# A change to a kernel

A Trainium2 kernel in raw Bass. Each change is traced through the code before it is run; then its result is given, and at the end why.

## The inputs

From the reference program:

~~~python
D_MODEL = 1024
BATCH = 1
SEQ = 512
DEPTH = 1
DEC_BATCH = 8
DEC_SEQ = 1
PAST_LEN = 4096
PAGE_SIZE = 128
HEAD_DIM = 64
N_HEADS_TOTAL = D_MODEL // HEAD_DIM
N_ATT_HEADS = N_HEADS_TOTAL // 2
N_RWKV_HEADS = N_HEADS_TOTAL - N_ATT_HEADS
ATT_WIDTH = N_ATT_HEADS * HEAD_DIM
RWKV_WIDTH = N_RWKV_HEADS * HEAD_DIM
DIL_PATTERNS = ((128, 1), (512, 4), (2048, 16))
MAX_WIN = max(w for w, _ in DIL_PATTERNS)
Q_BLOCK = 128
DECAY_LORA = max(32, int(round(1.8 * D_MODEL ** 0.5 / 32.0)) * 32)
AAA_LORA = max(32, int(round(1.8 * D_MODEL ** 0.5 / 32.0)) * 32)
GATE_LORA = max(32, int(round(0.6 * D_MODEL ** 0.8 / 32.0)) * 32)
D_FF = 256 * int(round(8 * D_MODEL / 3 / 256))
CONV_W = 3
LN_EPS = 1e-5
GN_EPS = 64e-5
ALPHA = (2.0 * DEPTH) ** 0.25
BETA = (8.0 * DEPTH) ** -0.25
RW_SPLITS = (RWKV_WIDTH, 2 * RWKV_WIDTH, 3 * RWKV_WIDTH, 3 * RWKV_WIDTH + DECAY_LORA, 3 * RWKV_WIDTH + DECAY_LORA + AAA_LORA)
IN_COLS = 3 * ATT_WIDTH + RW_COLS
~~~

The reference program's inputs, by name, type and shape:

~~~text
x_prompt: float32 [1, 512, 1024]
x_sample: float32 [8, 1, 1024]
cache_k_win: float32 [1, 8, 2048, 8, 64]
cache_v_win: float32 [1, 8, 2048, 8, 64]
state_shift: float32 [1, 8, 1024]
state_wkv: float32 [1, 8, 8, 64, 64]
state_conv: float32 [1, 8, 2, 2816]
w_in: float32 [1, 1024, 3360]
mu_shift: float32 [1, 1824]
w0: float32 [1, 512]
w_lora_up: float32 [1, 64, 512]
a0: float32 [1, 512]
a_lora_up: float32 [1, 64, 512]
g_lora_up: float32 [1, 160, 512]
k_k: float32 [1, 512]
k_a: float32 [1, 512]
r_k: float32 [1, 8, 64]
gn_w: float32 [1, 512]
gn_b: float32 [1, 512]
w_out: float32 [1, 1024, 1024]
ln1_g: float32 [1, 1024]
ln1_b: float32 [1, 1024]
w_ffn_in: float32 [1, 1024, 5632]
conv_w: float32 [1, 3, 2816]
conv_b: float32 [1, 2816]
w_ffn_out: float32 [1, 2816, 1024]
ln2_g: float32 [1, 1024]
ln2_b: float32 [1, 1024]
~~~

## The kernel

This version passes the check below. Parts that the changes do not touch are left out, as marked.

~~~python
import math
from contextlib import ExitStack
import numpy as np
import concourse.bass as bass
from concourse import mybir
F32 = mybir.dt.float32
F32R = mybir.dt.float32r
ALU = mybir.AluOpType
ACT = mybir.ActivationFunctionType
AX = mybir.AxisListType.X
P = 128
D = 1024
T = 512
B = 8
HD = 64
H = 8
AW = H * HD
# ... lines 18 to 22 left out
TB = T // P
CC = AW // P
XC = T + 2 * B
# ... lines 26 to 45 left out
J_V, J_K, J_KK, J_R = (3 + i * CC for i in range(4))
N_RW = N_IN - N_ATT
# ... lines 48 to 62 left out
NKV = 3
# ... lines 64 to 69 left out
CH = 64
NCH = T // CH
NLEV = 6
# ... lines 73 to 88 left out
def place(j):
    kind = (j - 3) // CC
    return j if j < 3 else (J_R, J_K, J_V)[kind] + (j - 3) % CC
def shape_constants():
    i = np.arange(P)
    c = {}
    c["ident"] = np.eye(P, dtype=np.float32)
    c["head_sum"] = (i[:, None] // HD == i[None, :] // HD).astype(np.float32)
    c["centre"] = c["ident"] - c["head_sum"] / HD
    c["ones32"] = np.ones((P, 32), np.float32)
    c["hsel"] = (np.arange(32)[None, :] == i[:, None] // HD).astype(np.float32) / HD
    g4 = np.arange(4)
    c["gsel"] = (i[:, None, None] == 32 * g4[None, :, None] + i[None, None, :] // HD).astype(np.float32)
    c["lsel"] = np.tile((i[:, None, None] == 32 * g4[None, :, None]).astype(np.float32), (1, 1, P))
    k, t = i % CH, np.arange(CH)
    lev = np.zeros((P, NLEV + 1, CH), np.float32)
    for l in range(NLEV):
        row, at = k[:, None] >> l, t[None, :] >> l
        if l == 0:
            row, at = at, row
        lev[:, l] = (row % 2 == 1) & (at == row - 1)
# ... lines 110 to 116 stand in the diff
    c["abias"] = np.where(n > 0, np.log(np.maximum(n, 1)) - slope[:, None, None] * dist, NEG).astype(np.float32)
    far = np.full((NSB, P), -1)
    far[0] = P - i
    far[1, :96] = 512 - 4 * i[:96]
    far[1, 96] = 0
    far[2, :96] = 2048 - 16 * i[:96]
    m = (far <= 128) * 1 + ((far % 4 == 0) & (far <= 512)) * 1 + (far % 16 == 0) * 1
    sb = np.where(far >= 0, np.log(np.maximum(m, 1)) - slope[:, None, None] * far, NEG)
    c["sbias"] = np.tile(sb.reshape(H, NSB * P), (B, 1)).astype(np.float32)
    r = i - 40 * (i // 32)
    c["own_head"] = ((r[:, None] == np.arange(AW)[None, :] // HD) & (r[:, None] < H)).astype(np.float32)
    row = np.arange(32)
    c["ksel"] = (row[None, None, :] == 2 * np.arange(CC)[None, :, None] + (i // HD)[:, None, None]).astype(np.float32)
    c["bsel"] = ((i % 32)[:, None, None] == 2 * np.arange(CC)[None, :, None] + (i // HD)[None, None, :])\
        .astype(np.float32).reshape(P, AW)
    c["quad"] = (i[:, None] // 32 == np.arange(4)).astype(np.float32)
    return c
def layer(nc, a):
    perm = ExitStack()
    def sem(name):
        return perm.enter_context(nc.semaphore(name))
    def sb(stack, name, shape, dt=F32):
        return stack.enter_context(nc.sbuf_tensor(name, shape, dt))
    def gap(stack, name, floats):
        sb(stack, "gap_" + name, [P, floats])
    banks = perm.enter_context(nc.psum_tensor("banks", [P, 8, 512], F32))
# ... lines 143 to 170 left out
    level = sb(mixer, "level", [P, NLEV + 1, CH])
    causal = sb(mixer, "causal", [P, 4 * CH])
    rw = sb(mixer, "rw", [P, N_RW + CC, XC])
# ... lines 174 to 176 left out
    aa = sb(mixer, "aa", [P, CC, XC])
    carry = sb(mixer, "carry", [P, (NCH + 1) * CC * HD])
    cum = carry[:, 0:CC * NCH * (CH + 1)].rearrange("p (c n t) -> p c n t", c=CC, n=NCH)
    st = carry[:, :].rearrange("p (n k) -> p n k", n=NCH + 1)
    refs = sb(mixer, "refs", [P, CC, NCH])
    dec = sb(mixer, "dec", [P, CC, NCH])
# ... lines 183 to 203 left out
    pb2 = ExitStack()
# ... lines 205 to 210 left out
    kv = sb(pb2, "kv", [P, NKV * NSB * AW])
    vt = sb(pb2, "vt", [P, TB, AW])
# ... lines 213 to 215 left out
    qs = sb(pb2, "qs", [P, 2, AW])
    srow = sb(pb2, "srow", [P, 3 * AW])
    sown = srow[:, 0:2 * AW].rearrange("p (g n) -> p g n", g=2)
    sscore = sb(pb2, "sscore", [P, NSB, B * H])
    sprob = sb(pb2, "sprob", [P, NSB, B * H])
    ssoft = qs[0:B * H, 0, 0:NSB * P]
# ... lines 222 to 231 stand in the diff
    nwu = sb(pb2, "nwu", [P, H, 2 * HD])
    mt = sb(pb2, "mt", [P, 2, CC * HD])
    nv = sb(pb2, "nv", [P, 2, CC * HD])
    snew = sb(pb2, "snew", [P, CC * HD])
    gate_up = sb(pb2, "gate_up", [P, 2, AW])
    gsel = sb(pb2, "gsel", [P, 4, P])
    gsq = sb(pb2, "gsq", [P, AW])
    gyc = sb(pb2, "gyc", [P, AW])
    gsb = sb(pb2, "gsb", [P, AW])
    yrow = sb(pb2, "yrow", [B, AW])
    pb2.close()
# ... lines 243 to 246 left out
    gap(pc, "tail", (NLEV + 1) * CH + 4 * CH + P - 34 * FT)
# ... lines 248 to 277 left out
    kv_landed = [sem(f"kv_landed{i}") for i in range(NKV)]
# ... lines 279 to 340 left out
    bo_done = sem("bo_done")
# ... lines 342 to 351 left out
    y_rows_ps = sem("y_rows_ps")
    y_dec = sem("y_dec")
    vt_ps = sem("vt_ps")
    vt_done = sem("vt_done")
    bt_ps = sem("bt_ps")
# ... lines 357 to 362 stand in the diff
    p_ps = sem("p_ps")
    p_done = sem("p_done")
    d_ps = sem("d_ps")
    d_done = sem("d_done")
    b1_ps = sem("b1_ps")
    b1_done = sem("b1_done")
    wu_ps = sem("wu_ps")
    wu_done = sem("wu_done")
# ... lines 371 to 373 left out
    nv_done = sem("nv_done")
    y0_done = sem("y0_done")
    ch_ps = sem("ch_ps")
    st_done = sem("st_done")
    yi_ps = sem("yi_ps")
    yi_done = sem("yi_done")
# ... lines 380 to 419 left out
        def own(signal):
            count[signal.name] = count.get(signal.name, 0) + 1
            engine.wait_ge(signal, count[signal.name])
# ... lines 423 to 429 left out
        return buf[:, 0:CC * w].rearrange("p (c t) -> p c t", c=CC)
    def unit_of(x, u):
        return x[:, :, u * P:(u + 1) * P] if u < TB else x[:, :, T + 1:XC:2]
    def mixed(x, u):
# ... lines 434 to 439 stand in the diff
            n = KT if s < N_IN else k_tiles(s - N_IN)
            if s >= 2:
                sp.wait_ge(w_hi_ready, s - 1)
                if s - 2 < N_IN:
# ... lines 444 to 447 left out
        def bias(h):
            if h >= 2:
                sp.wait_ge(a_biased, H * (h // 2))
            sp.dma_start(abias[:, h % 2, :], a["abias"][h]).then_inc(b_landed[h % 2], 16)
        def keys_of(b):
            r = b % NKV
            if b >= NKV:
                sp.wait_ge(s_red, b - NKV + 1)
# ... lines 456 to 461 left out
        def query(b):
            if b >= 2:
                sp.wait_ge(s_prod, b - 1)
            sp.dma_start(qs[:, b % 2, :], a["q_rows"][b:b + 1, :].broadcast_to([P, AW])).then_inc(q_landed[b % 2], 16)
# ... lines 466 to 560 left out
        sp.wait_ge(st_done, NCH)
        sp.dma_start(a["wkv_out"], st[:, NCH, :]).then_inc(outs, 16)
# ... lines 563 to 576 left out
    def _(pool):
        own = settled(pool)
# ... lines 579 to 590 left out
        def products(b):
            r = b % NKV
            pool.wait_ge(kv_landed[r], 64 * (b // NKV + 1))
# ... lines 594 to 617 left out
        def gate_parts(u):
# ... lines 619 to 624 left out
            pool.tensor_tensor(unit(gw_gate[:, u % 2, 0, :], u), unit(gsb, u),
                               par[:, C_GW:C_GW + CC].unsqueeze(2).broadcast_to([P, CC, w]), ALU.mult).then_inc(gn_g, 1)
# ... lines 627 to 630 left out
        def odd_low(half, i):
# ... lines 632 to 634 left out
            pool.tensor_tensor(x1_lo[:, x, span(half)], z[:, x, span(half)], x1_hi[:, x, span(half)].bitcast(F32),
                               ALU.subtract).then_inc(ln_lo_odd, 1)
# ... lines 637 to 656 left out
    def _(ac):
        own = settled(ac)
        def w_high(s):
# ... lines 660 to 662 left out
            ac.activation(w_hi[:, s % 2, :], w_raw[:, s % 2, :], ACT.Copy).then_inc(w_hi_ready, 1)
            own(w_hi_ready)
        def late_high(l):
# ... lines 666 to 677 left out
            ac.activation(w_at(l)[0][:, 0:n * P], w_raw[:, s % 2, 0:n * P], ACT.Copy).then_inc(w_hi_ready, 1)
# ... lines 679 to 682 left out
        for k in range(KT):
            ac.wait_ge(x_landed[k], 16)
            ac.activation(x_hi[:, k, :], att[:, k, :], ACT.Copy).then_inc(x_hi_ready, 1)
            own(x_hi_ready)
        def evac(s, half):
# ... lines 688 to 704 left out
            ac.activation(out, banks[:, (2 * s + half) % 3, 0:XH], ACT.Copy).then_inc(in_copied, 1)
# ... lines 706 to 718 left out
        def pt_copy(u):
# ... lines 720 to 724 left out
            ac.activation(pt[:, u % 2, 0:n], banks[:, 4 - u % 2, 0:n], ACT.Copy).then_inc(a_pt, 1)
            own(a_pt)
        def att_mix(c):
            ac.wait_ge(a_pv, TB * (c + 1))
            ac.activation(mixa_hi[:, c, 0:T], banks[:, 5, :], ACT.Copy).then_inc(a_mix_hi, 1)
# ... lines 730 to 736 left out
        def key_square(c):
# ... lines 738 to 740 left out
            ac.activation(ksq[:, c % 2, :], rw[:, J_KK + c, :], ACT.Square).then_inc(n_sq, 1)
            own(n_sq)
        def decays(c):
# ... lines 744 to 748 left out
            for i, sign in enumerate((-DEC, DEC)):
                ac.activation(edec[:, i, :, :], cum[:, c, :, :], ACT.Exp, scale=sign).then_inc(edec_done, 1)
                own(edec_done)
        for s in range(N_IN + 1):
# ... lines 753 to 756 left out
            if s == 1:
                ac.wait_ge(rw_ready, 1)
                ac.activation(rw[0:64, J_WA, :], rw[0:64, J_WA, :], ACT.Tanh).then_inc(lo_act, 1)
# ... lines 760 to 785 left out
        def rows_copy(i):
            ac.wait_ge(s_rows_ps, i + 1)
            ac.activation(srow[0:B, i * AW:(i + 1) * AW], banks[0:B, 7, :], ACT.Copy).then_inc(s_rows, 1)
            own(s_rows)
        def vt_copy(tb):
            ac.wait_ge(vt_ps, tb + 1)
            ac.activation(vt[:, tb, :], banks[:, 6, :], ACT.Copy).then_inc(vt_done, 1)
            own(vt_done)
        def x0_copy(n):
# ... lines 795 to 801 stand in the diff
            ac.activation(rhs2[:, :, HD:2 * HD], banks[:, 2, :].rearrange("p (h v) -> p h v", h=H), ACT.Copy)\
                .then_inc(b1_done, 1)
            own(b1_done)
        def wu_copy(n):
            for g, b in enumerate((3, 6)):
                ac.wait_ge(wu_ps, 2 * n + g + 1)
                ac.activation(nwu[:, 4 * g:4 * g + 4, :], banks[:, b, :].rearrange("p (h v) -> p h v", h=4),
                              ACT.Copy, scale=-1.0).then_inc(wu_done, 1)
                own(wu_done)
# ... lines 811 to 817 stand in the diff
                ac.activation(yy[:, :, q * CH:(q + 1) * CH],
                              banks[:, b, 256:512].rearrange("p (c t) -> p c t", c=CC), ACT.Copy)\
                    .then_inc(y0_done, 1)
                own(y0_done)
        def token_copy(n):
            for i in range(3):
                ac.wait_ge(bt_ps, 3 * n + i + 1)
                if i < 2:
                    ac.activation((atok if i == 0 else ktok)[:, :], banks[:, 6, :], ACT.Copy).then_inc(bt_done, 1)
                else:
                    ac.activation(rhs2[:, :, 0:HD], banks[:, 6, :].rearrange("p (h k) -> p h k", h=H), ACT.Copy)\
                        .then_inc(bt_done, 1)
                own(bt_done)
        ac.wait_ge(ga_done, 1)
        ac.activation(gath[:, :, 1, :], gath[:, :, 1, :], ACT.Exp, scale=-DEC).then_inc(ga_exp, 1)
        own(ga_exp)
        ac.wait_ge(ends_in, 2 * CC)
        ac.activation(dec[:, :, :], dec[:, :, :], ACT.Exp, scale=DEC).then_inc(ends_done, 1)
# ... lines 836 to 843 left out
        ac.activation(sixr[:, :], banks[0:6 * B, 7, :], ACT.Copy).then_inc(ga_row, 1)
# ... lines 845 to 847 left out
        for c in range(CC):
            ac.wait_ge(bo_done, c + 1)
            ac.activation(rw[:, J_V + c, :], rw[:, J_V + c, :], ACT.Identity, bias=col(C_GB + c)).then_inc(vb_done, 1)
            own(vb_done)
        ac.wait_ge(att_left, 16)
# ... lines 853 to 864 stand in the diff
                    own(s_prob)
                if n == TB - 1:
                    ac.activation(rw[:, J_G:J_G + 2, :], rw[:, J_G:J_G + 2, :], ACT.Sigmoid).then_inc(lo_act, 1)
                    own(lo_act)
# ... lines 869 to 872 left out
        def gate_copy(u):
# ... lines 874 to 877 left out
            ac.activation(gsb[:, 0:w], banks[:, 5, 0:w], ACT.Copy).then_inc(gn_gs, 1)
# ... lines 879 to 893 left out
        def gn_high(u):
            ac.wait_ge(gn_o, u + 1)
            ac.activation(mixed(mixb_hi, u), unit(gyc, u), ACT.Copy).then_inc(gn_hi, 1)
# ... lines 897 to 944 left out
        def ln_root(half):
            ac.wait_ge(n_sum, SQ_L + KT // 2 * (half + 1))
            ac.activation(lst[:, 1, :], banks[:, (3, 7)[half], Q:2 * Q], ACT.Sqrt,
                          bias=col(C_EPS), scale=1.0 / D).then_inc(n_root, 1)
# ... lines 949 to 967 left out
        for f in range(FT):
# ... lines 969 to 986 left out
            ac.activation(h_hi[:, f, :], hh[:, :], ACT.Copy).then_inc(h_hi_ready, 1)
# ... lines 988 to 1019 left out
    def _(ve):
        own = settled(ve)
        chain = [0]
        def link(ins):
            chain[0] += 1
            ins.then_inc(dve, 1)
            ve.wait_ge(dve, chain[0])
        def tt(out, a0, a1, op):
            return ve.tensor_tensor(out, a0, a1, op)
        def stt(out, a0, s, a1, op0, op1):
            return ve.scalar_tensor_tensor(out, a0, s, a1, op0, op1)
        def w_low(s):
            ve.wait_ge(w_hi_ready, s + 1)
            tt(w_lo[:, s % 2, :], w_raw[:, s % 2, :], w_hi[:, s % 2, :].bitcast(F32), ALU.subtract).then_inc(w_lo_ready, 1)
            own(w_lo_ready)
        w_low(0)
        for k in range(KT):
            ve.wait_ge(x_hi_ready, k + 1)
            tt(x_lo[:, k, :], att[:, k, :], x_hi[:, k, :].bitcast(F32), ALU.subtract).then_inc(x_lo_ready, 1)
# ... lines 1039 to 1044 left out
        def shift(s):
# ... lines 1046 to 1051 left out
            stt(out, out, col(C_MU + j), cur, ALU.mult, ALU.add).then_inc(rw_ready, 1)
            own(rw_ready)
        def soft(u):
# ... lines 1055 to 1061 left out
            stt(x, banks[:, 6 + u % 2, 0:n], HD ** -0.5, abias[:, h % 2, T - n:T], ALU.mult, ALU.add).then_inc(a_biased, 1)
# ... lines 1063 to 1065 left out
        def scale(u):
# ... lines 1067 to 1071 left out
        def mix_lo(c):
            ve.wait_ge(a_mix_hi, c + 1)
            tt(mixa_lo[:, c, 0:T], banks[:, 5, :], mixa_hi[:, c, 0:T].bitcast(F32), ALU.subtract).then_inc(a_mix_lo, 1)
            own(a_mix_lo)
        def key_in(c):
            ve.tensor_scalar(rw[:, J_KK + c, :], rw[:, J_K + c, :], col(C_KK + c), None, ALU.mult).then_inc(kk_in, 1)
            own(kk_in)
        def decay_sums(c):
# ... lines 1080 to 1085 left out
            tt(x, x, refs[:, c, :].unsqueeze(2).broadcast_to([P, NCH, CH + 1]), ALU.subtract).then_inc(ends_in, 1)
            own(ends_in)
            link(tt(dec[:, c, 0:NCH - 1], cum[:, c, 1:NCH, 0], cum[:, c, 0:NCH - 1, CH], ALU.subtract))
            ve.tensor_scalar(dec[:, c, NCH - 1:NCH], cum[:, c, NCH - 1:NCH, CH], -1.0, None, ALU.mult).then_inc(ends_in, 1)
            own(ends_in)
        def key_norm(c):
# ... lines 1092 to 1095 left out
            tt(kk2, kk2, banks[:, b:b + 2, 0:XH], ALU.mult).then_inc(kk_ap, 1)
# ... lines 1097 to 1100 left out
        def transform(c):
            link(stt(yy[:, c, :], rw[:, J_R + c, :], col(C_RK + c), rw[:, J_K + c, :], ALU.mult, ALU.mult))
            ve.wait_ge(edec_done, 2 * c + 2)
            for x, e in ((rw[:, J_KK + c, 0:T], edec[:, 0, :, 0:CH]), (rw[:, J_R + c, 0:T], edec[:, 0, :, 1:CH + 1]),
                         (aa[:, c, 0:T], edec[:, 1, :, 1:CH + 1]), (rw[:, J_K + c, 0:T], edec[:, 1, :, 1:CH + 1])):
                x = x.rearrange("p (n t) -> p n t", t=CH)
                tt(x, x, e, ALU.mult).then_inc(qb_done, 1)
                own(qb_done)
        for s in range(N_IN + 1):
# ... lines 1110 to 1119 left out
            if s == 7:
# ... lines 1121 to 1124 left out
                link(ve.reciprocal(knorm[:, :], knorm[:, :]))
                tt(kbig[:, :].rearrange("p (g t) -> p g t", g=4), knorm[:, :].unsqueeze(1).broadcast_to([P, 4, SUM]),
                   par[:, C_QUAD:C_QUAD + 4].unsqueeze(2).broadcast_to([P, 4, SUM]), ALU.mult).then_inc(n_inv, 1)
# ... lines 1128 to 1135 left out
            if 0 <= k < TICKS:
                for p in range(2):
                    soft(2 * k + p)
                for p in range(2):
                    scale(2 * k + p)
            if s in S_SHAPE:
                transform(S_SHAPE.index(s))
        for q, src in ((0, rw[:, J_R:J_R + CC]), (2, rw[:, J_K:J_K + CC]), (3, rw[:, J_V:J_V + CC]),
                       (4, rw[:, J_KK:J_KK + CC]), (5, aa)):
# ... lines 1145 to 1183 stand in the diff
                q = 2 * n + j
                tt(mt[:, j, :].rearrange("p (c k) -> p c k", c=CC),
                   banks[:, b, 0:256].rearrange("p (c k) -> p c k", c=CC),
                   eye.unsqueeze(1).broadcast_to([P, CC, CH]), ALU.add).then_inc(mr_done, 1)
                own(mr_done)
                r = rw[:, J_R:J_R + CC, q * CH:(q + 1) * CH]
                tt(r, r, banks[:, b, 256:512].rearrange("p (c t) -> p c t", c=CC), ALU.add).then_inc(mr_done, 1)
# ... lines 1191 to 1203 stand in the diff
            ve.wait_ge(y0_done, 2 * n + 2)
            skip = CH if n == 0 else 0
            y = yy[:, :, n * P + skip:n * P + P]
            tt(y, y, banks[:, 2, :].rearrange("p (c t) -> p c t", c=CC)[:, :, skip:P], ALU.add).then_inc(yi_done, 1)
            own(yi_done)
        def bonus(c):
            ve.wait_ge(bo_ps, c + 1)
            ve.wait_ge(vt_done, TB)
            v = rw[:, J_V + c, :].rearrange("p (a b) -> p a b", a=2)
            tt(v, banks[:, 2:4, 0:XH], v, ALU.mult).then_inc(bo_done, 1)
            own(bo_done)
        def s_score(b):
            r = b % NKV
            ve.wait_ge(s_prod, b + 1)
            ve.tensor_reduce(sscore[:, :, b * H:(b + 1) * H],
                             kv[:, r * NSB * AW:(r + 1) * NSB * AW].rearrange("p (t h d) -> p t h d", t=NSB, d=HD),
                             AX, ALU.add).then_inc(s_red, 1)
            own(s_red)
        def s_shifted():
            ve.wait_ge(s_st, 1)
            ve.wait_ge(late_landed, 32)
            link(stt(ssoft, banks[0:B * H, 7, 0:NSB * P], HD ** -0.5, sbias[:, :], ALU.mult, ALU.add))
            ve.tensor_reduce(sstat[:, 0:1], ssoft, AX, ALU.max, negate=True).then_inc(s_max, 1)
            own(s_max)
        def s_scaled():
            ve.wait_ge(s_exp, 1)
            link(ve.reciprocal(sstat[:, 2:3], sstat[:, 1:2]))
            ve.tensor_scalar(ssoft, ssoft, sstat[:, 2:3], None, ALU.mult).then_inc(s_prn, 1)
            own(s_prn)
        def own_heads(g):
            ve.wait_ge(own_landed, 16)
            ve.wait_ge(s_pv, NSB * (g + 1))
            tt(sown[:, g, :], banks[:, 7, :], low_up[:, :], ALU.mult).then_inc(s_own, 1)
            own(s_own)
        def state_sum(i):
            if i == 0:
                ve.wait_ge(sw_a, 1)
            else:
                ve.wait_ge(sw_a, 7)
            ve.tensor_reduce(ssa[:, i, :], swt[:, :, :], AX, ALU.add).then_inc(sw_y if i else sw_sa, 1)
            own(sw_y if i else sw_sa)
# ... lines 1245 to 1282 stand in the diff
                .then_inc(z_ready, 1)
            own(z_ready)
        def rwkv_sum(half, m):
            ve.wait_ge(o_ps, (Z_A, Z_B)[half] + m + 1)
            tt(z[:, m, span(half)], z[:, m, span(half)], banks[:, 2 * (m % 2), 0:TH], ALU.add).then_inc(z_ready, 1)
            own(z_ready)
        def gn_gted(u):
            ve.wait_ge(n_sq, SQ_G + u + 1)
            ve.wait_ge(gn_g, 2 * u + 1)
            tt(unit(gyc, u), unit(banks[:, 4, :], u), unit(gw_gate[:, u % 2, 0, :], u), ALU.mult).then_inc(gn_ya, 1)
# ... lines 1293 to 1300 left out
        def gn_out(u):
# ... lines 1302 to 1304 left out
            tt(unit(gyc, u), unit(gyc, u), unit(gw_gate[:, u % 2, 1, :], u), ALU.add).then_inc(gn_o, 1)
            own(gn_o)
        def gn_low(u):
            ve.wait_ge(gn_hi, u + 1)
            tt(mixed(mixb_lo, u), unit(gyc, u), mixed(mixb_hi, u).bitcast(F32), ALU.subtract).then_inc(gn_lo, 1)
# ... lines 1310 to 1314 left out
        tt(mixa_lo[:, :, T:TC], banks[:, 7, 0:CC * B].rearrange("p (c b) -> p c b", c=CC),
           mixa_hi[:, :, T:TC].bitcast(F32), ALU.subtract).then_inc(s_mix_lo, 1)
# ... lines 1317 to 1370 left out
        def ln_centre(half, i):
            ve.wait_ge(ln_mb, half + 1)
            x = z[:, 2 * i:2 * i + 2, span(half)]
            tt(x, x, across(1), ALU.subtract).then_inc(ln_c, 1)
# ... lines 1375 to 1421 left out
        for f in range(FT):
# ... lines 1423 to 1435 left out
            stt(cv[:, 0:n], g[:, 0:n], col(C_CW + f), cv[:, 0:n], ALU.mult, ALU.add).then_inc(cv_ready, 1)
# ... lines 1437 to 1443 left out
            tt(h_lo[:, f, :], hh[:, :], h_hi[:, f, :].bitcast(F32), ALU.subtract).then_inc(h_lo_ready, 1)
            own(h_lo_ready)
        def down_sum(m):
# ... lines 1447 to 1449 left out
            stt(z2, z2, ALPHA, banks[:, b:b + 2, 0:TH], ALU.mult, ALU.add).then_inc(z_ready, 1)
# ... lines 1451 to 1459 left out
        for c in range(KT - 1):
            x = z[:, c, :].rearrange("p (a b) -> p a b", a=2)
            tt(x, x, shift2, ALU.subtract).then_inc(ln_c, 1)
            own(ln_c)
        x = z[:, KT - 1, :].rearrange("p (a b) -> p a b", a=2)
        stt(x, x, ALPHA, shift2, ALU.mult, ALU.subtract).then_inc(ln_c, 1)
        own(ln_c)
        def l2_last(half):
            ve.wait_ge(late_used, (2 * FT + len(DOWN) * (KT - 1)) + half + 1)
            tt(z[:, KT - 1, span(half)], z[:, KT - 1, span(half)], banks[:, 2 + half, 0:TH], ALU.add)                .then_inc(z_ready, 1)
# ... lines 1470 to 1512 left out
    def _(pe):
        def mm(out, l, r, start=True, stop=True):
            return pe.matmul(out, l, r, start=start, stop=stop)
# ... lines 1516 to 1628 left out
        def vt_rows(tb):
            if tb == 0:
                pe.wait_ge(rw_ready, N_RW)
            else:
                pe.wait_ge(vt_done, tb)
            for c in range(CC):
                ins = pe.transpose(banks[:, 6, c * P:(c + 1) * P], rw[:, J_V + c, tb * P:tb * P + P], ident[:, :])
            ins.then_inc(vt_ps, 1)
        def gathered():
            pe.wait_ge(ga_done, 6)
            pe.wait_ge(ga_exp, 1)
            pe.wait_ge(s_rows, 3)
            for c in range(CC):
                ins = pe.transpose(banks[0:6 * B, 7, c * P:(c + 1) * P], gath[:, c, :, :].rearrange("p q b -> p (q b)"),
                                   ident[:, :])
            ins.then_inc(ga_ps, 1)
        def bonus(c):
            if c == 0:
                pe.wait_ge(late_landed, 32)
                pe.wait_ge(sc_done, 4)
            else:
                pe.wait_ge(bo_done, c)
# ... lines 1651 to 1653 left out
        def decode_scores():
            pe.wait_ge(s_red, B)
            pe.wait_ge(ga_row, 1)
            for t in range(NSB):
                ins = pe.transpose(banks[0:B * H, 7, t * P:(t + 1) * P], sscore[:, t, :], ident[:, :])
            ins.then_inc(s_st, 1)
# ... lines 1660 to 1665 left out
        def decode_values(v):
            g, t = divmod(v, NSB)
            landed = (4, 8, 16)[v // 2] if v % 2 == 0 else (8, 12, 16)[v // 2]
            pe.wait_ge(s_prob, 1)
            pe.wait_ge(vs_landed[v % 2], 16 * landed)
            if v == NSB:
                pe.wait_ge(s_own, 1)
            for j in range(4):
                ins = mm(banks[32 * j:32 * j + 32, 7, :], sprob[:, t, 32 * g:32 * g + 32],
                         kv[:, (v % 2) * 4 * AW + j * AW:(v % 2) * 4 * AW + (j + 1) * AW], t == 0, t == NSB - 1)
            ins.then_inc(s_pv, 1)
        def decode_sums():
            pe.wait_ge(s_own, 2)
            for g in range(2):
                for c in range(CC):
                    ins = mm(banks[:, 7, c * B + 4 * g:c * B + 4 * g + 4], sown[:, g, c * P:(c + 1) * P],
                             par[:, C_QUAD:C_QUAD + 4])
            ins.then_inc(s_sum, 1)
        def head(h):
# ... lines 1685 to 1717 stand in the diff
                if l == 1:
                    pe.wait_ge(x0_done, 2 * n + g + 1)
                else:
                    pe.wait_ge(d_done, k - 1)
# ... lines 1722 to 1780 stand in the diff
            pe.wait_ge(mr_done, 4 * (q // 2) + 4)
            for c in range(CC):
                for p in range(2):
                    ins = mm(banks[rows(p), 3, c * HD:(c + 1) * HD], mt[rows(p), q % 2, c * HD:(c + 1) * HD],
                             st[rows(p), q, c * HD:(c + 1) * HD])
            ins.then_inc(ch_ps, 1)
        def state_outputs(n):
            pe.wait_ge(mr_done, 4 * n + 4)
            pe.wait_ge(y0_done, 2 * n + 2)
            pe.wait_ge(st_done, 2 * n + 1)
            for j in range(2):
# ... lines 1792 to 1794 left out
                for c in range(CC):
                    for p in range(2):
                        ins = mm(banks[rows(p), 2, c * P + j * CH:c * P + (j + 1) * CH], st[rows(p), q, c * HD:(c + 1) * HD],
                                 rw[rows(p), J_R + c, q * CH:(q + 1) * CH])
            ins.then_inc(yi_ps, 1)
        def to_tokens(n, i):
            if i >= 1:
                pe.wait_ge(bt_done, 3 * n + i)
            elif n == 0:
                pe.wait_ge(vt_done, TB)
            else:
                pe.wait_ge(y0_done, 2 * n - 1)
            x = (aa[:, 0:CC, :], rw[:, J_K:J_K + CC, :], rw[:, J_KK:J_KK + CC, :])[i]
            for c in range(CC):
                ins = pe.transpose(banks[:, 6, c * P:(c + 1) * P], x[:, c, n * P:n * P + P], ident[:, :])
            ins.then_inc(bt_ps, 1)
        pe.wait_ge(in_copied, 2 * N_IN)
        pe.wait_ge(a_biased, UNITS)
# ... lines 1813 to 1862 stand in the diff
        def parts(out, l, c0, count, hi, lo, cols, first, last, beside=None):
            wh, wl = w_at(l)
            for k in range(count):
                c = slice((c0 + k) * P, (c0 + k + 1) * P)
                xh, xl = hi(k)[:, cols], lo(k)[:, cols]
                mm(out, wh[:, c], xh, first and k == 0, False)
                mm(out, wh[:, c], xl, False, False)
                ins = mm(out, wl[:, c], xh, False, last and k == count - 1)
# ... lines 1871 to 1892 left out
        def gate(u):
# ... lines 1894 to 1900 left out
            tok = slice(u * P, (u + 1) * P) if u < TB else slice(T + 1, XC, 2)
# ... lines 1902 to 1906 left out
        def gn_centre(u):
            if u < TB:
                pe.wait_ge(yi_done, u + 1)
# ... lines 1910 to 1913 left out
            mm(unit(banks[:, 4, :], u), centre[:, :], unit_of(yy, u)).then_inc(gn_c, 1)
# ... lines 1915 to 1984 left out
        def ln_sum(half, c):
            pe.wait_ge(z_ready, (Z_A, Z_B)[half] + c + 1)
            if (half, c) == (0, 0):
                pe.wait_ge(st_done, NCH)
# ... lines 1989 to 2161 left out
def kernel(**inputs):
# ... lines 2163 to 2180 left out
    rows = [mu_tiles] + [w[n].reshape(-1, P) for n in
                         ("w0", "a0", "k_k", "k_a", "r_k", "gn_w", "gn_b", "ln1_g", "ln1_b", "ln2_g", "ln2_b",
                          "conv_w", "conv_b")]
# ... lines 2184 to 2215 left out
    new = slice(T + 1, XC, 2)
# ... lines 2217 to 2223 left out
~~~

## The check

Each version is built for the chip and then run in the instruction-level simulator with its race detector on. The run must end, and the outputs must be finite and agree with the reference within bounds. A version can fail by a data race, a semaphore race, a deadlock, NaN or inf, wrong values, a read of memory that it has not written, or a refusal by the build. The simulator fills memory that was never written with NaN and refuses most reads of bytes that still belong to an earlier tile.

## Change 1, to the kernel above

~~~diff
--- before.py
+++ after.py
@@ -110,7 +110,7 @@
     lev[:, NLEV] = k[:, None] == t[None, :]
     c["level"] = lev
     before, upto = k[:, None] < t[None, :], k[:, None] <= t[None, :]
-    c["causal"] = np.concatenate([before, upto, before, upto], 1).astype(np.float32)
+    c["causal"] = np.concatenate([before, upto, before, lev[:, 0]], 1).astype(np.float32)
     dist = (T - P) + i[:, None] - np.arange(T)[None, :]
     n = (dist >= 0) * ((dist <= 128) * 1 + (dist % 4 == 0) * 1 + (dist % 16 == 0) * 1)
     slope = 2.0 ** -np.arange(1, H + 1)
@@ -222,10 +222,10 @@
     sbias = sb(pb2, "sbias", [B * H, NSB * P])
     sstat = sb(pb2, "sstat", [B * H, 4])
     head_sum = sb(pb2, "head_sum", [P, P])
-    ms = sb(pb2, "ms", [P, 2, H, 4 * CH])
+    ms = sb(pb2, "ms", [P, 2, H, 3 * CH])
+    lower = sb(pb2, "lower", [P, H, 2, CH])
     xx = sb(pb2, "xx", [P, H, 2, CH])
     xf = sb(pb2, "xf", [P, H, CH])
-    pm = sb(pb2, "pm", [P, H, CH])
     rhs2 = sb(pb2, "rhs2", [P, H, 2 * HD])
     atok = sb(pb2, "atok", [P, AW])
     ktok = sb(pb2, "ktok", [P, AW])
@@ -357,6 +357,7 @@
     bt_done = sem("bt_done")
     sc_ps = sem("sc_ps")
     sc_done = sem("sc_done")
+    pc_ps = sem("pc_ps")
     xt_done = sem("xt_done")
     x0_ps = sem("x0_ps")
     x0_done = sem("x0_done")
@@ -434,6 +435,10 @@
         return x[:, :, u * P:(u + 1) * P] if u < TB else x[:, :, T:TC]
     def span(half):
         return slice(half * TH, (half + 1) * TH)
+    def post_bank(n, p):
+        return 2 + p if n == 0 else (3, 6)[p]
+    def value_bank(n, p):
+        return 2 + p if n == 0 else (2, 6)[p]
     @block.sync
     def _(sp):
         def weights(s):
@@ -795,7 +800,7 @@
             for g in range(2):
                 ac.wait_ge(x0_ps, 2 * n + g + 1)
                 ac.activation(xx[:, 4 * g:4 * g + 4, 0, :],
-                              banks[:, 4 + g, 0:256].rearrange("p (h s) -> p h s", h=4), ACT.Copy).then_inc(x0_done, 1)
+                              banks[:, 4 * g, 0:256].rearrange("p (h s) -> p h s", h=4), ACT.Copy).then_inc(x0_done, 1)
                 own(x0_done)
         def b1_copy(n):
             ac.wait_ge(b1_ps, n + 1)
@@ -811,7 +816,10 @@
         def ny_copy(n):
             ac.wait_ge(ny_ps, n + 1)
             for j, b in enumerate((6, 2)):
-                ac.activation(nv[:, j, :], banks[:, b, 0:256], ACT.Copy).then_inc(nv_done, 1)
+                for c in range(CC):
+                    x = slice(c * HD, (c + 1) * HD)
+                    ins = ac.activation(nv[:, j, x], banks[:, b, x], ACT.Copy, scale=dec[:, c, 2 * n + j:2 * n + j + 1])
+                ins.then_inc(nv_done, 1)
                 own(nv_done)
             for j, b in enumerate((6, 2)):
                 q = 2 * n + j
@@ -853,12 +861,11 @@
         for n in range(TB):
             if n >= 1:
                 b1_copy(n - 1)
+                wu_copy(n - 1)
                 if n == 2:
                     ac.wait_ge(s_max, 1)
                     ac.activation(ssoft, ssoft, ACT.Exp, bias=sstat[:, 0:1], accum_out=sstat[:, 1:2]).then_inc(s_exp, 1)
                     own(s_exp)
-                wu_copy(n - 1)
-                if n == 2:
                     ac.wait_ge(s_pback, 1)
                     ac.activation(sprob[:, :, :], banks[:, 7, 0:NSB * B * H].rearrange("p (t n) -> p t n", t=NSB),
                                   ACT.Copy).then_inc(s_prob, 1)
@@ -1145,39 +1152,46 @@
             ve.tensor_copy(gath[:, :, q, :], src[:, :, T + 1:XC:2]).then_inc(ga_done, 1)
             own(ga_done)
         eye = level[:, NLEV, :]
-        def masked(n, g):
+        def inverse_start(n, g):
             ve.wait_ge(sc_ps, 2 * n + g + 1)
-            for p in range(2):
-                tt(ms[:, n % 2, 4 * g + p:4 * g + 4:2, :],
-                   banks[:, 2 * g + p, :].rearrange("p (c s) -> p c s", c=2),
-                   causal[:, :].unsqueeze(1).broadcast_to([P, 2, 4 * CH]), ALU.mult).then_inc(sc_done, 1)
-                own(sc_done)
             hs = slice(4 * g, 4 * g + 4)
-            link(tt(pm[:, hs, :], ms[:, n % 2, hs, 0:CH], level[:, 0, :].unsqueeze(1).broadcast_to([P, 4, CH]),
-                    ALU.mult))
-            tt(xx[:, hs, 1, :], eye.unsqueeze(1).broadcast_to([P, 4, CH]), pm[:, hs, :], ALU.subtract)\
+            link(tt(lower[:, hs, :, :].rearrange("p (c b) a s -> p b c (a s)", b=2),
+                    banks[:, 4 * g:4 * g + 2, 0:256].rearrange("p b (c s) -> p b c s", c=2),
+                    causal[:, 2 * CH:4 * CH].unsqueeze(1).unsqueeze(1).broadcast_to([P, 2, 2, 2 * CH]), ALU.mult))
+            tt(xx[:, hs, 1, :], eye.unsqueeze(1).broadcast_to([P, 4, CH]), lower[:, hs, 1, :], ALU.subtract)\
                 .then_inc(xt_done, 1)
             own(xt_done)
+        def key_masks(n):
+            ve.wait_ge(pc_ps, 3 * n + 1)
+            for p in range(2):
+                tt(ms[:, n % 2, p::2, CH:3 * CH], banks[:, post_bank(n, p), :].rearrange("p (c s) -> p c s", c=CC),
+                   causal[:, 0:2 * CH].unsqueeze(1).broadcast_to([P, CC, 2 * CH]), ALU.mult).then_inc(sc_done, 1)
+                own(sc_done)
+        def value_mask(n, p):
+            ve.wait_ge(pc_ps, 3 * n + p + 2)
+            tt(ms[:, n % 2, p::2, 0:CH], banks[:, value_bank(n, p), 0:256].rearrange("p (c s) -> p c s", c=CC),
+               causal[:, CH:2 * CH].unsqueeze(1).broadcast_to([P, CC, CH]), ALU.mult).then_inc(sc_done, 1)
+            own(sc_done)
         def halves(n, l):
             for g in range(2):
                 k = (NLEV - 1) * 2 * n + 2 * (l - 1) + g
                 hs = slice(4 * g, 4 * g + 4)
                 ve.wait_ge(p_ps, k + 1)
-                tt(pm[:, hs, :], banks[:, 4 + g, 0:256].rearrange("p (h s) -> p h s", h=4),
+                tt(lower[:, hs, 1, :], banks[:, 4 * g, 0:256].rearrange("p (h s) -> p h s", h=4),
                    level[:, l, :].unsqueeze(1).broadcast_to([P, 4, CH]), ALU.mult).then_inc(p_done, 1)
                 own(p_done)
-        def updates(n, l):
-            for g in range(2):
-                k = (NLEV - 1) * 2 * n + 2 * (l - 1) + g
-                hs = slice(4 * g, 4 * g + 4)
-                ve.wait_ge(d_ps, k + 1)
-                if l < NLEV - 1:
-                    x = xx[:, hs, :, :].rearrange("p h a s -> p (h a s)")
-                    tt(x, x, banks[:, g, :], ALU.subtract).then_inc(d_done, 1)
-                else:
-                    tt(xf[:, hs, :], xx[:, hs, 1, :], banks[:, g, 0:256].rearrange("p (h s) -> p h s", h=4),
-                       ALU.subtract).then_inc(d_done, 1)
-                own(d_done)
+        def update(n, l, g):
+            k = (NLEV - 1) * 2 * n + 2 * (l - 1) + g
+            hs = slice(4 * g, 4 * g + 4)
+            ve.wait_ge(d_ps, k + 1)
+            if l < NLEV - 1:
+                x = xx[:, hs, :, :].rearrange("p h a s -> p a h s")
+                tt(x, x, banks[:, 4 * g:4 * g + 2, 256:512].rearrange("p a (h s) -> p a h s", h=4), ALU.subtract)\
+                    .then_inc(d_done, 1)
+            else:
+                tt(xf[:, hs, :], xx[:, hs, 1, :], banks[:, 4 * g + 1, 256:512].rearrange("p (h s) -> p h s", h=4),
+                   ALU.subtract).then_inc(d_done, 1)
+            own(d_done)
         def transitions(n):
             ve.wait_ge(mr_ps, n + 1)
             for j, b in enumerate((2, 3)):
@@ -1191,13 +1205,14 @@
                 own(mr_done)
         def chain_state(q):
             ve.wait_ge(nv_done, q + 1)
-            new = nv[:, q % 2, :]
-            if q >= 1:
+            if q == 0:
+                ins = ve.tensor_copy(st[:, 1, :], nv[:, 0, :])
+            else:
                 ve.wait_ge(ch_ps, q)
-                link(tt(snew[:, :], nv[:, q % 2, :], banks[:, 3, 0:256], ALU.add))
-                new = snew[:, :]
-            tt(st[:, q + 1, :].rearrange("p (c v) -> p c v", c=CC), new.rearrange("p (c v) -> p c v", c=CC),
-               dec[:, :, q].unsqueeze(2).broadcast_to([P, CC, HD]), ALU.mult).then_inc(st_done, 1)
+                for c in range(CC):
+                    x = slice(c * HD, (c + 1) * HD)
+                    ins = stt(st[:, q + 1, x], banks[:, 3, x], dec[:, c, q:q + 1], nv[:, q % 2, x], ALU.mult, ALU.add)
+            ins.then_inc(st_done, 1)
             own(st_done)
         def add_y(n):
             ve.wait_ge(yi_ps, n + 1)
@@ -1245,38 +1260,48 @@
         ve.wait_ge(slot_used, N_IN)
         ve.wait_ge(a_mix_hi, CC)
         ve.wait_ge(ends_done, 1)
-        masked(0, 0)
-        masked(0, 1)
+        inverse_start(0, 0)
+        inverse_start(0, 1)
+        key_masks(0)
         for n in range(TB):
             for l in range(1, NLEV):
                 halves(n, l)
-                if n == 0 and l >= 3:
-                    s_score(l - 3)
+                if n == 0 and l == 1:
+                    value_mask(0, 0)
+                    value_mask(0, 1)
+                if n >= 1 and l == 1:
+                    key_masks(n)
+                if n >= 1 and l in (2, 3):
+                    value_mask(n, l - 2)
+                if n == 0 and l >= 4:
+                    s_score(l - 4)
                 if n == 1:
-                    s_score(l + 2)
+                    s_score(l + 1)
                 if (n, l) == (2, 1):
+                    s_score(B - 1)
+                if (n, l) == (2, 2):
                     s_shifted()
-                if (n, l) == (2, 2):
+                    state_sum(0)
+                if (n, l) == (2, 3):
                     s_scaled()
-                if (n, l) == (2, 3):
-                    state_sum(0)
                 if (n, l) == (3, 2):
+                    state_sum(1)
+                if (n, l) == (3, 3):
                     own_heads(0)
-                if (n, l) == (3, 1):
-                    state_sum(1)
                 if l == 5 and n >= 1:
-                    chain_state(2 * n - 2)
-                updates(n, l)
+                    chain_state(2 * n - 1)
+                for g in range(2):
+                    update(n, l, g)
+                    if l == 5 and n + 1 < TB:
+                        inverse_start(n + 1, g)
                 if n == 0 and l >= 2:
                     bonus(l - 2)
                 if l == 3 and n >= 1:
                     transitions(n - 1)
+                if l == 4 and n >= 1:
+                    chain_state(2 * n - 2)
             if n >= 1:
-                chain_state(2 * n - 1)
                 add_y(n - 1)
-            if n + 1 < TB:
-                masked(n + 1, 0)
-                masked(n + 1, 1)
         def attn_sum(m, half):
             ve.wait_ge(o_ps, 2 * m + half + 1)
             stt(z[:, m, span(half)], z[:, m, span(half)], ALPHA, banks[:, half, 0:TH], ALU.mult, ALU.add)\
@@ -1685,33 +1710,52 @@
             return 64 * (h % 2), h // 2, slice(h * HD, (h + 1) * HD)
         def rows(j):
             return slice(CH * j, CH * j + CH)
-        def chunk_scores(n, g):
+        def inverse_scores(n, g):
             if n == 0:
                 pe.wait_ge(qb_done, 4 * CC)
-            if n >= 1:
-                pe.wait_ge(d_done, 2 * (NLEV - 1) * n)
-            if n >= 1 and g == 1:
-                pe.wait_ge(bo_done, CC)
-            if g == 1 and n >= 2:
-                pe.wait_ge(st_done, 2 * n - 2)
-                pe.wait_ge(yi_done, n - 1)
-            for c in (2 * g, 2 * g + 1):
-                for i, x in enumerate((aa[:, c, :], rw[:, J_K + c, :])):
+            else:
+                pe.wait_ge(p_done, 2 * (NLEV - 1) * n - 1 + g)
+            for i in range(2):
+                c = 2 * g + i
+                for a in range(2):
                     for j in range(2):
                         tok = slice((2 * n + j) * CH, (2 * n + j + 1) * CH)
                         for p in range(2):
-                            o = banks[rows(j), 2 * g + p, 256 * (c % 2) + 2 * CH * i:256 * (c % 2) + 2 * CH * (i + 1)]
-                            ins = mm(o.rearrange("p (a t) -> p a t", a=2), x[rows(p), tok],
-                                     rw[rows(p), J_KK + c:J_R + c + 1:CC, tok])
+                            ins = mm(banks[rows(j ^ 1 ^ a), 4 * g + p, (2 * i + a) * CH:(2 * i + a + 1) * CH],
+                                     aa[rows(p), c, tok], rw[rows(p), J_KK + c, tok])
             ins.then_inc(sc_ps, 1)
-        def start_inverse(n):
-            for g in range(2):
-                pe.wait_ge(xt_done, 2 * n + g + 1)
-                for i in range(4):
-                    for j in range(2):
-                        ins = mm(banks[rows(j), 4 + g, i * CH:(i + 1) * CH], xx[rows(j), 4 * g + i, 1, :],
-                                 level[rows(j), NLEV, :])
-                ins.then_inc(x0_ps, 1)
+        def key_scores(n):
+            if n >= 1:
+                pe.wait_ge(st_done, 2 * n - 2)
+                pe.wait_ge(bt_done, 3 * n)
+            for c in range(CC):
+                for j in range(2):
+                    tok = slice((2 * n + j) * CH, (2 * n + j + 1) * CH)
+                    for p in range(2):
+                        o = banks[rows(j), post_bank(n, p), 2 * CH * c:2 * CH * (c + 1)]
+                        ins = mm(o.rearrange("p (a t) -> p a t", a=2), rw[rows(p), J_K + c, tok],
+                                 rw[rows(p), J_KK + c:J_R + c + 1:CC, tok])
+            ins.then_inc(pc_ps, 1)
+        def value_scores(n, p):
+            if n == 0:
+                pe.wait_ge(sc_done, 2)
+            elif p == 0:
+                pe.wait_ge(b1_done, n)
+            else:
+                pe.wait_ge(wu_done, 2 * n)
+            for c in range(CC):
+                for j in range(2):
+                    tok = slice((2 * n + j) * CH, (2 * n + j + 1) * CH)
+                    ins = mm(banks[rows(j), value_bank(n, p), c * CH:(c + 1) * CH], aa[rows(p), c, tok],
+                             rw[rows(p), J_R + c, tok])
+            ins.then_inc(pc_ps, 1)
+        def start_inverse(n, g):
+            pe.wait_ge(xt_done, 2 * n + g + 1)
+            for i in range(4):
+                for j in range(2):
+                    ins = mm(banks[rows(1 - j), 4 * g, i * CH:(i + 1) * CH], xx[rows(j), 4 * g + i, 1, :],
+                             level[rows(j), NLEV, :])
+            ins.then_inc(x0_ps, 1)
         def half_products(n, l):
             for g in range(2):
                 k = (NLEV - 1) * 2 * n + 2 * (l - 1) + g
@@ -1722,59 +1766,71 @@
                 for i in range(4):
                     h = 4 * g + i
                     for j in range(2):
-                        ins = mm(banks[rows(j), 4 + g, i * CH:(i + 1) * CH], ms[rows(j), n % 2, h, 0:CH],
-                                 xx[rows(j), h, 0, :])
+                        ins = mm(banks[rows(j), 4 * g, i * CH:(i + 1) * CH], lower[rows(1 - j), h, 0, :],
+                                 xx[rows(1 - j), h, 0, :])
                 ins.then_inc(p_ps, 1)
-        def full_products(n, l):
-            for g in range(2):
-                k = (NLEV - 1) * 2 * n + 2 * (l - 1) + g
-                pe.wait_ge(p_done, k + 1)
-                for i in range(4):
-                    h = 4 * g + i
-                    for j in range(2):
-                        if l == NLEV - 1:
-                            ins = mm(banks[rows(j), g, i * CH:(i + 1) * CH], pm[rows(j), h, :], xx[rows(j), h, 1, :])
-                        else:
-                            o = banks[rows(j), g, 2 * i * CH:2 * (i + 1) * CH]
-                            mm(o[:, 0:CH], xx[rows(j), h, 1, :], pm[rows(j), h, :])
-                            ins = mm(o[:, CH:2 * CH], pm[rows(j), h, :], xx[rows(j), h, 1, :])
-                ins.then_inc(d_ps, 1)
+        def full_products(n, l, g):
+            k = (NLEV - 1) * 2 * n + 2 * (l - 1) + g
+            pe.wait_ge(p_done, k + 1)
+            for i in range(4):
+                h = 4 * g + i
+                o = slice(256 + i * CH, 256 + (i + 1) * CH)
+                for j in range(2):
+                    ins = mm(banks[rows(j), 4 * g + 1, o], lower[rows(j), h, 1, :], xx[rows(j), h, 1, :])
+                    if l < NLEV - 1:
+                        ins = mm(banks[rows(1 - j), 4 * g, o], xx[rows(j), h, 1, :], lower[rows(j), h, 1, :])
+            ins.then_inc(d_ps, 1)
         def value_side(n):
             pe.wait_ge(sc_done, 4 * n + 4)
+            if n >= 1:
+                pe.wait_ge(yi_done, n)
             for h in range(H):
                 for j in range(2):
-                    ins = mm(banks[rows(j), 2, h * HD:(h + 1) * HD], ms[rows(j), n % 2, h, 2 * CH:3 * CH],
+                    ins = mm(banks[rows(j), 2, h * HD:(h + 1) * HD], ms[rows(j), n % 2, h, CH:2 * CH],
                              vt[rows(j), n, h * HD:(h + 1) * HD])
             ins.then_inc(b1_ps, 1)
         def solved(n):
             pe.wait_ge(b1_done, n + 1)
             pe.wait_ge(bt_done, 3 * n + 3)
             pe.wait_ge(d_done, 2 * (NLEV - 1) * (n + 1))
+            pe.wait_ge(st_done, 2 * n)
+            pe.wait_ge(sc_done, min(4 * n + 6, 4 * TB))
             for g in range(2):
                 for i in range(4):
                     for j in range(2):
                         ins = mm(banks[rows(j), (3, 6)[g], i * P:(i + 1) * P], xf[rows(j), 4 * g + i, :],
                                  rhs2[rows(j), 4 * g + i, :])
                 ins.then_inc(wu_ps, 1)
-        def heads_by_chunk():
-            return [(c, j, p, 2 * c + p) for c in range(CC) for j in range(2) for p in range(2)]
         def step_terms(n):
             pe.wait_ge(wu_done, 2 * n + 2)
-            for c, j, p, h in heads_by_chunk():
-                w = nwu[rows(j), h, 0:HD]
-                mm(banks[rows(p), 2 + j, c * HD:(c + 1) * HD], w, atok[rows(j), h * HD:(h + 1) * HD])
-                ins = mm(banks[rows(p), 2 + j, 256 + c * CH:256 + (c + 1) * CH], w, ms[rows(j), n % 2, h, CH:2 * CH])
+            pe.wait_ge(sc_done, min(4 * n + 7, 4 * TB))
+            for c in range(CC):
+                for a in range(2):
+                    for j in range(2):
+                        for p in range(2):
+                            h = 2 * c + p
+                            x = ms[rows(j), n % 2, h, 0:CH] if a else atok[rows(j), h * HD:(h + 1) * HD]
+                            ins = mm(banks[rows(p), 2 + j, 256 * a + c * CH:256 * a + (c + 1) * CH],
+                                     nwu[rows(j), h, 0:HD], x)
             ins.then_inc(mr_ps, 1)
         def value_terms(n):
             pe.wait_ge(mr_done, 4 * n + 2)
-            for c, j, p, h in heads_by_chunk():
-                u, v = nwu[rows(j), h, HD:2 * HD], vt[rows(j), n, h * HD:(h + 1) * HD]
-                o = banks[rows(p), (6, 2)[j], c * HD:(c + 1) * HD]
-                mm(o, atok[rows(j), h * HD:(h + 1) * HD], u, True, False)
-                mm(o, ktok[rows(j), h * HD:(h + 1) * HD], v, False, True)
-                o = banks[rows(p), (6, 2)[j], 256 + c * CH:256 + (c + 1) * CH]
-                mm(o, u, ms[rows(j), n % 2, h, CH:2 * CH], True, False)
-                ins = mm(o, v, ms[rows(j), n % 2, h, 3 * CH:4 * CH], False, True)
+            pe.wait_ge(sc_done, min(4 * n + 8, 4 * TB))
+            for c in range(CC):
+                for a in range(4):
+                    for j in range(2):
+                        for p in range(2):
+                            h = 2 * c + p
+                            u, v = nwu[rows(j), h, HD:2 * HD], vt[rows(j), n, h * HD:(h + 1) * HD]
+                            o = banks[rows(p), (6, 2)[j], 256 * (a // 2) + c * CH:256 * (a // 2) + (c + 1) * CH]
+                            if a == 0:
+                                mm(o, atok[rows(j), h * HD:(h + 1) * HD], u, True, False)
+                            elif a == 1:
+                                mm(o, ktok[rows(j), h * HD:(h + 1) * HD], v, False, True)
+                            elif a == 2:
+                                mm(o, u, ms[rows(j), n % 2, h, 0:CH], True, False)
+                            else:
+                                ins = mm(o, v, ms[rows(j), n % 2, h, 2 * CH:3 * CH], False, True)
             ins.then_inc(ny_ps, 1)
         def chain_step(q):
             pe.wait_ge(st_done, q)
@@ -1813,50 +1869,62 @@
         pe.wait_ge(a_pt, UNITS)
         pe.wait_ge(a_mix_hi, CC)
         pe.wait_ge(a_mix_lo, CC)
+        inverse_scores(0, 0)
+        inverse_scores(0, 1)
+        key_scores(0)
         token_rows(0)
-        chunk_scores(0, 0)
+        start_inverse(0, 0)
         token_rows(1)
-        chunk_scores(0, 1)
+        start_inverse(0, 1)
+        vt_rows(0)
         token_rows(2)
-        vt_rows(0)
-        start_inverse(0)
-        gathered()
         vt_rows(1)
         for n in range(TB):
             for l in range(1, NLEV):
                 half_products(n, l)
-                if n >= 1 and l <= 4:
-                    (value_side, solved, step_terms, value_terms)[l - 1](n - 1)
-                if n >= 2 and l == 5:
-                    chain_step(2 * n - 2)
-                if (n, l) in ((0, 1), (0, 2)):
-                    vt_rows(1 + l)
-                if (n, l) == (2, 3):
+                if n >= 1 and l <= 3:
+                    (value_side, solved, step_terms)[l - 1](n - 1)
+                if n >= 1 and l == 1:
+                    key_scores(n)
+                if n >= 1 and l in (2, 3):
+                    value_scores(n, l - 2)
+                if (n, l) == (2, 4):
                     decode_back()
-                if (n, l) in ((2, 4), (2, 5)):
-                    decode_values(l - 4)
-                if n == 3 and l != 2:
-                    decode_values((2, 0, 3, 4, 5)[l - 1])
-                if n >= 1 and l == NLEV - 1:
+                if n >= 1 and l == 4:
+                    if n >= 2:
+                        chain_step(2 * n - 2)
+                    value_terms(n - 1)
+                if (n, l) == (0, 1):
+                    value_scores(0, 0)
+                    value_scores(0, 1)
+                    gathered()
+                if (n, l) in ((0, 2), (0, 3)):
+                    vt_rows(l)
+                if (n, l) == (2, 5):
+                    decode_values(0)
+                if n == 3 and l != 3:
+                    decode_values((1, 2, 0, 3, 4)[l - 1])
+                if l == NLEV - 1:
+                    if n >= 1:
+                        chain_step(2 * n - 1)
                     to_tokens(n, 0)
-                full_products(n, l)
+                for g in range(2):
+                    if l == NLEV - 1 and n + 1 < TB:
+                        inverse_scores(n + 1, g)
+                    full_products(n, l, g)
                 if n == 0 and l >= 2:
                     bonus(l - 2)
-                if l == NLEV - 1:
-                    if n == 0:
-                        to_tokens(n, 0)
-                    to_tokens(n, 1)
-            if n == 1:
-                decode_scores()
+                if (n, l) == (2, 1):
+                    decode_scores()
+            to_tokens(n, 1)
             if n >= 1:
-                chain_step(2 * n - 1)
                 state_outputs(n - 1)
             if n + 1 < TB:
-                chunk_scores(n + 1, 0)
-                chunk_scores(n + 1, 1)
+                start_inverse(n + 1, 0)
             to_tokens(n, 2)
             if n + 1 < TB:
-                start_inverse(n + 1)
+                start_inverse(n + 1, 1)
+        decode_values(NKV + 2)
         pe.wait_ge(d_done, 2 * (NLEV - 1) * TB)
         pe.wait_ge(st_done, NCH - 2)
         pe.wait_ge(yi_done, TB - 1)
~~~

### Trace

1. Hunks in order.
- `causal` block 4 becomes `lev[:, 0]`.
- `ms` shrinks to 3*CH, `lower` [P,H,2,CH] replaces `pm`; the total is unchanged (-1024 +1024 -512 floats).
- New semaphore `pc_ps`; helpers `post_bank` (2,3 then 3,6) and `value_bank` (2,3 then 2,6).
- ACT: `x0_copy` reads banks 0/4; `ny_copy` scales per c by `dec`; `wu_copy` moves ahead of the exp.
- DVE: `inverse_start`, `key_masks`, `value_mask`, `update`, new `chain_state`, new loop.
- PE: `inverse_scores` (banks 4g, 4g+1), `key_scores`, `value_scores`, `start_inverse(n,g)`, products in banks 4g/4g+1, reordered `step_terms`/`value_terms`, new loop.

2. Correction: the total is 512 floats smaller, so space closes.

3. Values of `lower`. `inverse_scores` writes bank 4g+p, columns (2i+a)*64. For a=0 chunk j goes to rows(j^1); for a=1 to rows(j). The view "(c b) a s -> p b c (a s)" gives head 4g+2i+p = 2c+p. a=0 is masked by `before` and sits on swapped rows; a=1 is masked by `lev[:,0]` on natural rows. `start_inverse` writes rows(1-j), so `xx[...,0]` is swapped, and `half_products` reads both operands at rows(1-j). `full_products` puts the xx0 update in rows(1-j) of bank 4g and the xx1 update in bank 4g+1, matching "p a h s". `ms` is now [a·r | k·kk | k·r], and the readers use 0:CH, CH:2CH, 2CH:3CH accordingly. The algebra matches, including `st = bank*dec + nv*dec`.

4. Row tiles into one bank. The Trainium skill, PSUM page, says different row tiles may not write one bank at the same time without synchronisation. In the old `half_products`, input rows(j) wrote output rows(j): different quadrants. The new `half_products`, `start_inverse` and the second `full_products` matmul swap halves, so consecutive j still land on different partitions. The same columns and partitions from different row tiles? `full_products` bank 4g: j=0 writes 64-127, j=1 writes 0-63; disjoint. But across functions, bank 4g rows(0): `half_products` from row tile 1 (columns 0:256), the xx0 update also from row tile 1. Consistent. `inverse_scores` writes bank 4g+p from row tile p into both halves, next to `full_products`. At l=5: `inverse_scores(n+1,g)` writes bank 4g+1 from tile 1 to both halves, columns 0:256; then `full_products(n,5,g)` writes bank 4g+1 rows(0) from tile 0, columns 256:512. Its wait `p_done >= k+1` is already met, since `inverse_scores` waited for 10(n+1)-1+g = k+1. Order in the last iteration (i=1,a=1): j=0,p=1 writes bank 4g+1 rows(0) from tile 1; j=1,p=0 writes bank 4g; j=1,p=1 writes bank 4g+1 rows(1). The next matmul, j=0 of `full_products`, writes bank 4g+1 rows(0) from tile 0, two matmuls after tile 1 wrote that bank and quadrant, with no semaphore between. A possible collision, on disjoint columns.

5. Bank 4g/4g+1 against DVE. `inverse_scores(n+1,g)` waits for `halves(n,5,g)`, the last reader of bank 4g 0:256; `update(n,4,g)` precedes it on DVE with `own`. `inverse_start(n+1,g)` reads the banks after `update(n,5,g)`, which waited `d_ps`. It overwrites `lower[hs]`, whose last PE readers are `full_products(n,5,g)`: covered by the same `d_ps` wait. `start_inverse` waits `xt_done`, after the bank read. `half_products` l=1 waits `x0_done`. While DVE reads bank 0/1 in `update(n,5,0)`, PE writes banks 4/5. Closed.

6. Banks 2/3 at n=0. `key_scores(0)` follows the waits on `in_copied`, `a_pt`, `a_mix_*`. `value_scores(0,·)` waits `sc_done>=2`; `bonus(0)` waits `sc_done>=4`, the value masks. `value_scores(0,1)` writes bank 3 while `value_mask(0,0)` reads bank 2: different banks. Closed.

7. n>=1, bank 2. `value_side(n-1)` waits `yi_done >= n-1` (for index 0, none; bank 2's last reader is `bonus(3)` on DVE). Is `bo_done>=4` known to PE? DVE runs `bonus(3)` after `inverse_start(1,1)` at l=5. PE: `bonus(3)`, `to_tokens`, `start_inverse(1,·)` on `xt_done` 3,4 (before the bonus), then `half_products(1,1)` on `x0_done`. ACT's lines around `x0_copy` in the loop are left out. ACT waits `bo_done` c+1 for all c before `for n in range(TB)`. That placement would need `x0_copy(0)` and `vt_copy` earlier (lines 836-847 left out). `to_tokens(0,1)` waits `bt_done>=1`, and `token_copy(0)` would have to run after the `vb` loop or before it. The old code carried `pe.wait_ge(bo_done, CC)` in `chunk_scores(1,1)` before touching banks 2/3; the change removes it. If `token_copy(0)` sits inside the n loop, as `b1_copy(n-1)` at its head suggests, `bt_done>=1` implies `bo_done>=4`, and `value_side(0)` and `key_scores(1)` (`bt_done>=3`) are covered. PE issues `bonus(3)` before `to_tokens(0,1)`, so no cycle: `to_tokens(0,0)` needs only `vt_done`. Closed through `bt_done`, conditional on that placement.

8. n=1 sequence. l=1: `key_scores(1)` writes banks 3, 6; DVE `key_masks(1)` gives `sc_done` 5,6. l=2: `solved(0)` waits `sc_done>=6` and writes 3, 6. `value_scores(1,0)` writes bank 2 after `b1_done>=1`; mask gives 7. l=3: `step_terms(0)` waits `wu_done>=2`, `sc_done>=7`, writes 2, 3. `value_scores(1,1)` writes bank 6 after `wu_done>=2`; mask gives 8. l=4: `value_terms(0)` waits `sc_done>=8` and `mr_done>=2` (bank 2 read), writes 6, 2. For n=3, `value_terms(2)` needs 16 = min(16,16). Counts agree.

9. Bank 3 and the chain. n=2: `key_scores(2)` waits `st_done>=2`: `chain_state(1)` read bank 3 at n=1,l=5. `chain_step(2)` at l=4 waits `mr_done>=8`; DVE `chain_state(2)` at l=4 needs `nv_done>=3` from `value_terms(1)`, issued next. `chain_step(3)` waits `st_done>=3`. `to_tokens(n,0)` waits `y0_done>=2n-1` for bank 6. `ms` slot n%2 rewritten by `key_masks(n)` after `value_terms(n-2)`: ordered through `pc_ps`. No cycle.

10. Multi-instruction signals. `ny_copy` and `chain_state` signal on the last of four; queues are strict FIFO, and the slices are disjoint. `dec` as ACT scale was written by ACT (`ends_done`) much earlier.

11. Decode path. `s_score` 0,1 at n=0; 2-6 at n=1; 7 at (2,1). PE `decode_scores` after `full_products(2,1)` waits `s_red>=8`, met. DVE `s_shifted` at (2,2) follows. ACT n=2: `wu_copy(1)`, then `s_max`, exp, then `s_pback`, from `decode_back` at (2,4), issued before `value_terms(1)`, so `ny_copy(1)` is not stuck. `s_scaled` at (2,3) precedes. With NSB=3, values 0,1,2 then `own_heads(0)` at (3,3), value 3 at l=4 waits `s_own`. Value 5 = NKV+2 ends it. `state_sum` depends on Pool lines left out.

12. Accumulation in `value_terms`: a=0 starts four groups (j picks the bank, p the partition half), a=1 completes them before a=2's start clears the bank. No interleaved start in one bank and quadrant.

13. Weighing. The handshakes in steps 5-11 close with tailored waits. Remaining risks: step 4's row-tile proximity on disjoint columns (possible), the removed `bo_done` wait, and left-out Pool ordering. The riskiest new access is `value_side(0)` overwriting bank 2 after `bonus(3)`, closed by `pe.wait_ge(bt_done, 3 * n + i)` in `to_tokens`. No fault is certain, so the forecast is a pass.

Verdict before the run: it passes the check (chance of passing: 62 in 100).

### Result

The version failed with a data race.

~~~text
PsumBankConflict: PSUM bank conflict (core 0): PE WRITE(banks) and the earlier PE WRITE(banks) both use PSUM bank 1, partitions 0-31, and nothing orders them: the earlier instruction is PE instruction #1888 and engine PE is only synchronized with PE instructions through #1862. PSUM collision: two Tensor Engine matmuls from different row tiles (stationary operands at SBUF partitions 64 and 0, tiling mode 64x64) write the same PSUM bank quadrant (partitions 0-63 and 0-63) without ordering. The PE array runs different row tiles of one tiling mode concurrently; on trn2 this is NRT error 1004 (PSUM_COLLISION) at 4 or more fp32 columns per matmul and silently wrong sums at 1-2 columns.
Prior Instruction I-6908 :  PE Matmult out=[dt.float32@banks_set+704:[[4096, 64], [1, 64]]] in=[dt.float32@rw_set+648512:[[10032, 64], [1, 64]], dt.float32@aa_set+135824:[[2112, 64], [1, 64]]] start_tensor_calc=True stop_tensor_calc=True tile_size=(64, 64) tile_position=(64, 0) 
Current Instruction I-6912 :  PE Matmult wait:S[p_done]>=9 out=[dt.float32@banks_set+768:[[4096, 64], [1, 64]]] in=[dt.float32@xx_set+64:[[1024, 64], [1, 64]], dt.float32@lower_set+64:[[1024, 64], [1, 64]]] start_tensor_calc=True stop_tensor_calc=True tile_size=(64, 64) tile_position=(0, 0) 
~~~

## Trying a fix

Step 4 found it. At n=0, l=5, g=0, `inverse_scores(1, 0)` is #1888 (I-6908: bank 1, column 192, tile 64), and `full_products(0, 5, 0)` is I-6912 (column 256, tile 0). `p_done>=9` was already met. PE must wait for its own `sc_ps`.

~~~diff
--- before.py
+++ after.py
@@ -1912,4 +1912,5 @@
                     if l == NLEV - 1 and n + 1 < TB:
                         inverse_scores(n + 1, g)
+                        pe.wait_ge(sc_ps, 2 * n + g + 3)
                     full_products(n, l, g)
                 if n == 0 and l >= 2:
~~~

`inverse_scores(n + 1, g)` raises `sc_ps` to 2n+g+3 on its last matmul, so the wait orders all its writes before the tile 0 write, for both g and n = 0 to 2. It needs only PE's own issued work, so it adds no cycle. The other printed tile switches in banks 2, 3 and 6 pass through a reader's semaphore. A fault hidden by the first, such as the removed `bo_done` wait or left-out Pool and ACT order, is the remaining risk; a pass is likelier. Chance of passing: 76 in 100.

The patched version passed the check.

The pass confirms that a completion wait between the two calls is enough (the patched version was not run on a chip). It cures the fault: the six pairs of calls of the reported kind, `g` 0 and 1 for n = 0 to 2, are ordered, and no arithmetic changes. It gives up the overlap of the tail of `inverse_scores` with the start of `full_products`. The same wait could stand inside `full_products`, under `l == NLEV - 1 and n + 1 < TB`.

## Why change 1 failed

The Trainium skill's PSUM page decides it: different row tiles of one tiling mode may not write one bank × quadrant without synchronisation, and different columns do not help. Before the change `chunk_scores` first waited on `d_done`, and `masked` read its result before the next products could start. On a chip, harm is likely at 64 fp32 columns per matmul (not run on a chip).

The trace in hindsight. Step 4 named the exact pair and showed that the `p_done` wait was already met, then ended with "A possible collision, on disjoint columns." Step 13 decided the forecast with "No fault is certain". Two things were assumed without checking: that disjoint columns soften the conflict, and that matmuls in between make it a matter of timing. The printed loop has no wait on `sc_ps` between the two calls, so the pair is unordered on every schedule.

One miscount in step 4: the second write is the third matmul after the first, with two between. One slip in step 5, without effect on the verdict: `update(n, 5, 0)` reads bank 1 only; it is `inverse_start(n + 1, 0)` that reads banks 0 and 1.

The second suspicion, the removed `bo_done` wait of step 7, is not restored in the patched version, and the check did not report it. That step closes it through where `token_copy(0)` is called, which stands in left-out lines.

To carry over. When a change lets PE matmuls of one tiling mode write one PSUM bank, in one routine or in several, list row tile and output quadrant for each matmul. If different row tiles write the same bank × quadrant and no wait or explicit drain covers the earlier matmul's completion, count it as a definite conflict, whatever the columns.
